# A change to a kernel

A Trainium2 kernel in raw Bass. Each change is traced through the code before it is run; then its result is given, and at the end why.

## The inputs

From the reference program:

~~~python
D_MODEL = 1024
BATCH = 1
SEQ = 2048
DEPTH = 1
DEC_BATCH = 1
DEC_SEQ = 64
PAST_LEN = 512
CHUNK = 64
Q_BLOCK = 128
MIX_WIDTH = D_MODEL
GLA_WIDTH = MIX_WIDTH // 2
GLA_HEADS = 4
GLA_DV = GLA_WIDTH // GLA_HEADS
GLA_DK = GLA_DV // 2
GLA_KEY = GLA_HEADS * GLA_DK
GATE_RANK = 16
GATE_NORM = 16.0
SB_WIDTH = MIX_WIDTH - GLA_WIDTH
SB_HEADS = 8
SB_HD = SB_WIDTH // SB_HEADS
D_FF = 4 * D_MODEL
EPS = 1e-6
SPLITS = (GLA_KEY, GLA_KEY, GLA_WIDTH, GLA_WIDTH, GATE_RANK, SB_WIDTH, SB_WIDTH, SB_WIDTH)
IN_COLS = sum(SPLITS)
SPLIT_IDX = [int(i) for i in np.cumsum(SPLITS)[:-1]]
kernel_name = 'gla_stickbreaking_hybrid_stream_step'
_drawn_inputs = setup_inputs
def setup_inputs(seed: int = 0) -> dict:
    key = jax.random.key(seed)
    ks = jax.random.split(key, 20)
    f32 = jnp.float32
    nrm = lambda k, s, sc: jax.random.normal(k, s, f32) * sc
    return {
        'x_prompt': nrm(ks[0], (BATCH, SEQ, D_MODEL), 1.0),
        'x_sample': nrm(ks[1], (DEC_BATCH, DEC_SEQ, D_MODEL), 1.0),
        'cache_sb_k': nrm(ks[2], (DEPTH, DEC_BATCH, PAST_LEN, SB_HEADS, SB_HD), 1.0),
        'cache_sb_v': nrm(ks[3], (DEPTH, DEC_BATCH, PAST_LEN, SB_HEADS, SB_HD), 1.0),
        'state_gla': nrm(ks[4], (DEPTH, DEC_BATCH, GLA_HEADS, GLA_DK, GLA_DV), 0.5),
        'norm1_g': 1.0 + nrm(ks[5], (DEPTH, D_MODEL), 0.02),
        'w_in': nrm(ks[6], (DEPTH, D_MODEL, IN_COLS), D_MODEL ** -0.5),
        'w_a2': nrm(ks[7], (DEPTH, GATE_RANK, GLA_KEY), GATE_RANK ** -0.5),
        'b_a2': nrm(ks[8], (DEPTH, GLA_KEY), 0.1),
        'q_norm_g': 1.0 + nrm(ks[9], (DEPTH, SB_HD), 0.02),
        'k_norm_g': 1.0 + nrm(ks[10], (DEPTH, SB_HD), 0.02),
        'gla_norm_g': 1.0 + nrm(ks[11], (DEPTH, GLA_DV), 0.02),
        'w_out': nrm(ks[12], (DEPTH, MIX_WIDTH, D_MODEL), MIX_WIDTH ** -0.5),
        'norm2_g': 1.0 + nrm(ks[13], (DEPTH, D_MODEL), 0.02),
        'w_up': nrm(ks[14], (DEPTH, D_MODEL, D_FF), D_MODEL ** -0.5),
        'w_down': nrm(ks[15], (DEPTH, D_FF, D_MODEL), D_FF ** -0.5),
    }
def setup_inputs(seed=0):
    import zlib
    import numpy as np
    out = dict(_drawn_inputs(seed))
    spreads = {}
    factors = {'q_norm_g': 52.858, 'gla_norm_g': 6.638, 'norm2_g': 3.265}
    for name, (base, spread) in spreads.items():
        noise = np.random.default_rng([zlib.crc32(name.encode()), seed]).standard_normal(out[name].shape)
        drawn = base * np.exp(spread * noise) if base else spread * noise
        out[name] = __import__('jax').numpy.asarray(drawn.astype(out[name].dtype))
    for name, factor in factors.items():
        out[name] = (out[name] * factor).astype(out[name].dtype)
    return out
~~~

## The kernel

This version passes the check below. Parts that the changes do not touch are left out, as marked.

~~~python
from contextlib import ExitStack
import concourse.bass as bass
from concourse import mybir
F32 = mybir.dt.float32
F32R = mybir.dt.float32r
ALU = mybir.AluOpType
ACT = mybir.ActivationFunctionType
AX = mybir.AxisListType
P = 128
D = 1024
KC = D // P
SEQ, DEC, PAST = 2048, 64, 512
TILES = SEQ // P + 1
ROWS = TILES * P
KEYS = SEQ + PAST + P
NEW_KEY_COL = SEQ + PAST
GLA_HEADS, DK, DV = 4, 64, 128
# ... lines 18 to 23 left out
CHUNK = 64
LEVELS = (32, 16, 8, 4, 2, 1)
# ... lines 26 to 31 left out
class Pool:
# ... lines 33 to 41 left out
    def sb(self, name, shape, dt=F32):
        return self.ctx.enter_context(self.nc.sbuf_tensor(f"{self.tag}_{name}", shape, dt))
    def ps(self, name, shape, dt=F32):
        return self.ctx.enter_context(self.nc.psum_tensor(f"{self.tag}_{name}", shape, dt))
    def sem(self, name):
        self.semaphores.append(self.nc.alloc_semaphore(f"{self.tag}_{name}"))
        return self.semaphores[-1]
    def sems(self, name, n):
        return [self.sem(f"{name}{i}") for i in range(n)]
# ... lines 51 to 54 left out
def stop_at(eng, sem, value, passed):
    eng.wait_ge(sem, value)
    eng.sem_inc(passed, 1)
def bcast_rows(ap, n):
    return bass.AP(tensor=ap.tensor, offset=ap.offset, ap=[[0, P], [1, n]])
def rows(ap, t, n=1):
    return ap[bass.ds(t * P, n * P), :]
# ... lines 62 to 65 left out
def phase_cache(nc, cache_k, cache_v, ident, kT, vS):
    nt = PAST // P
    with Pool(nc, "cc") as m:
# ... lines 69 to 75 left out
        s_id, s_kin, s_vin = m.sem("id"), m.sem("kin"), m.sem("vin")
        s_kh, s_vh, s_kl, s_vl = m.sem("kh"), m.sem("vh"), m.sem("kl"), m.sem("vl")
        s_tp, s_ev, s_out = m.sem("tp"), m.sem("ev"), m.sem("out")
# ... lines 79 to 108 left out
        def _(pe):
            pe.wait_ge(s_id, 16)
            pe.wait_ge(s_kl, 1)
            for n in range(nt * 2):
# ... lines 113 to 115 left out
                for h in range(4):
                    src = raw(ks[:, t, 4 * g + h]).rearrange("p a d -> p (a d)")
                    last = pe.transpose(tp[:, n % 2, h, :], src, idt[:])
                last.then_inc(s_tp, 1)
def phase_project(nc, x, norm_g, w_in, w_a2, b_a2, qg, kg, ident, qT, kT, vS, new_k, new_v, gqk, gv, sgate, la):
    with Pool(nc, "pj") as m:
# ... lines 122 to 155 left out
        s_c, s_cs = m.sem("consts"), m.sem("consts_set")
        s_x, s_sq, s_r1, s_rx, s_xn = m.sems("x", 2), m.sem("sq"), m.sem("r1"), m.sem("rx"), m.sem("xn")
        s_tx, s_txf, s_xh = m.sem("tx"), m.sem("txf"), m.sem("xh")
        s_wa, s_wah, s_wal = m.sem("wa"), m.sem("wah"), m.sem("wal")
        s_wr, s_wh, s_wl = m.sem("wr"), m.sem("wh"), m.sem("wl")
        s_ae, s_la = m.sem("ae"), m.sems("la", 2)
        s_pj, s_bank = m.sem("pj"), m.sem("bank")
        s_qs, s_qr, s_qp, s_qq, s_qg, s_qh, s_ql, s_tT, s_ev = [m.sem(n) for n in
            ("qs", "qr", "qp", "qq", "qg", "qh", "ql", "tT", "ev")]
        s_kd, s_sd = m.sems("kd", 2), m.sems("sd", 2)
        s_vh, s_vd, s_vsd = m.sem("vh"), m.sems("vd", 2), m.sems("vsd", 2)
        s_pass, s_passed = m.sem("pass"), m.sem("passed")
        s_ge, s_gp, s_gr, s_ngd = m.sem("ge"), m.sem("gp"), m.sem("gr"), m.sems("ngd", 2)
# ... lines 169 to 175 left out
        def _(sp):
# ... lines 177 to 191 left out
            sp.wait_ge(s_cs, 3)
            sp.dma_start(war[:, :, 0:RANK], w_in[:, C_ALR:C_ALR + RANK].rearrange("(c p) n -> p c n", p=P)).then_inc(s_wa, 16)
            load_w(0, 0)
            def body(b, nt, last):
# ... lines 196 to 201 left out
                for n in range(len(items) + 2):
                    if n < len(items) and items[n][1] == 0:
# ... lines 204 to 206 left out
                        elif not last:
# ... lines 208 to 210 left out
                    if 1 <= n <= len(items):
                        g, j = items[n - 1]
                        sample = last and j == nt - 1
                        row = b * BT + j
                        drained = b * NG * BT + n + BANKS
                        if g == K_:
                            sp.wait_ge(s_qg, b * 2 * BT + nt + j + 1)
                            sp.dma_start(new_k[SEQ:SEQ + DEC, :] if sample else rows(new_k, row),
                                         kn[0:DEC, j % 2] if sample else kn[:, j % 2]).then_inc(s_kd[j % 2], 16)
                        elif g == V_:
                            sp.wait_ge(s_bank, drained)
                            sp.dma_start(new_v[SEQ:SEQ + DEC, :] if sample else rows(new_v, row),
                                         vn[0:DEC, j % 2] if sample else vn[:, j % 2]).then_inc(s_vd[j % 2], 16)
                            key = NEW_KEY_COL if sample else row * P
                            sp.dma_start(vS[bass.ds(key, P), :], raw(vst[:, j % 2]).rearrange("p h a d -> p (h a d)")).then_inc(s_vsd[j % 2], 16)
# ... lines 226 to 229 left out
                    if n >= 2:
                        g, j = items[n - 2]
                        if g <= K_:
                            q = g * nt + j
                            stop_at(sp, s_ev, (b * 2 * BT + q + 1) * 2 + RING, s_passed)
                            col = NEW_KEY_COL if g == K_ and last and j == nt - 1 else (b * BT + j) * P
                            sp.dma_start((qT, kT)[g][:, :, bass.ds(col, P)].rearrange("h p k -> p h k"),
# ... lines 237 to 242 left out
        def _(pool):
            pool.memset(half_pow[:], -0.5).then_inc(s_cs, 1)
            pool.memset(war, 0.0).then_inc(s_cs, 1)
            pool.memset(alrT[:], 1.0).then_inc(s_cs, 1)
            pool.wait_ge(s_c, 96)
            pool.tensor_scalar(g64[:, 0], g64[:, 0], HD ** -0.5, 1.0, ALU.mult, ALU.mult).then_inc(s_cs, 1)
            pool.wait_ge(s_cs, 4)
# ... lines 250 to 255 left out
            def body(b, nt, last):
                for j in range(nt):
                    t = b * BT + j
                    stop_at(pool, s_sq, t + 1, s_pass)
                    pool.tensor_scalar(ssx[:, j % 2, 1:2], ssx[:, j % 2, 0:1], 1.0 / D, EPS, ALU.mult, ALU.add).then_inc(s_r1, 1)
# ... lines 261 to 263 left out
                for n in range(len(items) + 1):
                    if n < len(items):
                        g, j = items[n]
                        if g <= K_:
# ... lines 268 to 270 left out
                            pool.tensor_scalar(ms8[:, q % 2], ss8[:, q % 2], 1.0 / HD, EPS, ALU.mult, ALU.add).then_inc(s_qp, 1)
                            pool.wait_ge(s_qp, c + 1)
                            pool.tensor_tensor(r8[:, q % 2], ms8[:, q % 2], half_pow[:], ALU.pow).then_inc(s_qq, 1)
                        elif g == GATE_:
                            stop_at(pool, s_ge, b * BT + j + 1, s_pass)
                            pool.tensor_scalar(ge[:, j % 2], ge[:, j % 2], 1.0, 1.0, ALU.add, ALU.mult).then_inc(s_gp, 1)
                    if n >= 1:
                        g, j = items[n - 1]
                        if g <= K_:
# ... lines 280 to 289 left out
                            pool.tensor_tensor(oo, nq[:, q % 2].rearrange("p (h d) -> p h d", d=HD),
                                               g64[:, g:g + 1].to_broadcast([P, SB_HEADS, HD]), ALU.mult).then_inc(s_qg, 1)
                    if n < len(items) and items[n][1] == 1:
# ... lines 293 to 295 left out
                        elif not last:
# ... lines 297 to 299 left out
        def _(act):
# ... lines 301 to 309 left out
            def square(b, j):
# ... lines 311 to 316 left out
                act.activation(xn[:, j % 2], xb[:, j % 2], ACT.Square, accum_out=ssx[:, j % 2, 0:1]).then_inc(s_sq, 1)
            def body(b, nt, last):
# ... lines 319 to 339 left out
                for n in range(len(items) + 2):
# ... lines 341 to 378 left out
                    if n < len(items) and items[n][1] == 1:
# ... lines 380 to 382 left out
                        elif not last:
# ... lines 384 to 387 left out
        def _(dve):
# ... lines 389 to 393 left out
            def body(b, nt, last):
                for j in range(nt):
                    t = b * BT + j
                    dve.wait_ge(s_rx, t + 1)
                    dve.scalar_tensor_tensor(out=xn[:, j % 2], in0=xb[:, j % 2], scalar=ssx[:, j % 2, 2:3], in1=gb[:],
                                             op0=ALU.mult, op1=ALU.mult).then_inc(s_xn, 1)
                    for a in range(2):
                        dve.wait_ge(s_xh, 2 * t + a + 1)
                        dst = xh[:, 4 * a:4 * a + 4, j * P:(j + 1) * P]
                        dve.tensor_tensor(xl[:, 4 * a:4 * a + 4, j * P:(j + 1) * P],
                                          tx[:, a].rearrange("p (c k) -> p c k", k=P), raw(dst), ALU.subtract).then_inc(s_txf, 1)
# ... lines 405 to 415 left out
                for n in range(len(items) + 1):
                    if n >= 1:
                        g, j = items[n - 1]
                        if g <= K_:
# ... lines 420 to 422 left out
                            dve.tensor_tensor(nq[:, q % 2].rearrange("p (h d) -> p h d", d=HD),
                                              pj[:, (n - 1) % 4].rearrange("p (h d) -> p h d", d=HD),
                                              r8[:, q % 2].unsqueeze(2).to_broadcast([P, SB_HEADS, HD]), ALU.mult).then_inc(s_bank, 1)
                    if n < len(items):
                        g, j = items[n]
                        bank = pj[:, n % 4]
                        if g <= K_:
                            q = g * nt + j
                            dve.wait_ge(s_qs, b * 2 * BT + q + 1)
                            dve.tensor_reduce(ss8[:, q % 2], tmp[:, q % 2].rearrange("p (h d) -> p h d", d=HD),
                                              AX.X, ALU.add).then_inc(s_qr, 1)
# ... lines 434 to 437 left out
                        else:
                            q = (g - 3) * nt + j
                            dve.wait_ge(s_ngd[q % 2], 16 * (b * 3 * BT // 2 + q // 2))
                            if g == GATE_:
# ... lines 442 to 444 left out
                                dve.tensor_tensor(ng[:, q % 2], bank, ge[:, j % 2], ALU.mult).then_inc(s_bank, 1)
# ... lines 446 to 458 left out
        def _(pe):
# ... lines 460 to 462 left out
            pe.wait_ge(s_cs, 3)
            pe.wait_ge(s_wal, 1)
            def body(b, nt, last):
# ... lines 466 to 512 left out
NL = len(LEVELS)
DCOLS = (NL + 1) * P
SCOLS = NL * CHUNK + P
def right(ap, level):
    return ap.rearrange("p (n a l) -> p n a l", a=2, l=LEVELS[level])[:, :, 1, :]
def phase_gla(nc, gqk, gv, sgate, la, gla_g, state_in, ident, sum_mats, end_mat, score_mask, mix, new_state):
    with Pool(nc, "gl") as m:
        idt = m.sb("idt", [P, P])
        am = m.sb("am", [P, DCOLS])
        ae = m.sb("ae", [P, P])
        mask = m.sb("mask", [P, SCOLS])
        gb = m.sb("gb", [P, GLA_HEADS, DV])
        half_pow = m.sb("half_pow", [P, GLA_HEADS])
        qk = m.sb("qk", [P, 2, 512])
        lat = m.sb("lat", [P, 2, 256])
        sg = m.sb("sg", [P, 2, 512])
        v = m.sb("v", [P, 2, 512])
        qkT = m.sb("qkT", [P, 2, 4, P])
        ex = m.sb("ex", [P, 2, 2, DCOLS])
        kx = m.sb("kx", [P, 2, 2, NL, P])
        qx = m.sb("qx", [P, 2, 2, NL, P])
# ... lines 534 to 540 stand in the diff
        ms4 = m.sb("ms4", [P, GLA_HEADS])
        r4 = m.sb("r4", [P, GLA_HEADS])
        on = m.sb("on", [P, 512])
        sgg = m.sb("sgg", [P, 3, 512])
        mo = m.sb("mo", [P, 2, 512])
        pt = m.ps("pt", [P, 512])
        pd = m.ps("pd", [P, 2, 512])
        pn = m.ps("pn", [P, 512])
        psc = m.ps("psc", [P, 2, 512])
# ... lines 550 to 558 stand in the diff
        block = m.block()
        LAST = TILES - 1
        def pipeline(eng, slot):
            slot(0, 0, (1,), False)
            slot(0, 1, (1, 2), False)
            with eng.Fori(0, (LAST - 2) // 2) as i:
                slot(i + 1, 0, (3, 1, 2), False)
                slot(i + 1, 1, (3, 1, 2), False)
            slot(LAST // 2, 0, (3, 1, 2), False)
            slot(LAST // 2, 1, (3, 2), True)
            slot(LAST // 2 + 1, 0, (3,), False)
        def before(h, p, n):
            q = p - n
            h = h + q // 2
            return h, q % 2, h * 2 + q % 2
        @block.sync
        def _(sp):
            sp.dma_start(idt[:], ident).then_inc(s_c, 16)
            sp.dma_start(am[:], sum_mats).then_inc(s_c, 16)
            sp.dma_start(ae[:], end_mat).then_inc(s_c, 16)
            sp.dma_start(mask[:], score_mask).then_inc(s_c, 16)
            for h in range(GLA_HEADS):
                sp.dma_start(gb[:, h], bcast_rows(gla_g, DV)).then_inc(s_c, 16)
            def load(h, p):
                t = h * 2 + p
                for dst, src in ((qk, gqk), (lat, la), (sg, sgate)):
                    sp.dma_start(dst[:, p], rows(src, t)).then_inc(s_in[p], 16)
            load(0, 0)
            load(0, 1)
            def slot(h, p, stages, sample):
                t = h * 2 + p
                if 1 in stages:
                    if 3 in stages:
                        sp.wait_ge(s_o, 4 * (t - 1))
                    sp.dma_start(v[:, p], rows(gv, t)).then_inc(s_v[p], 16)
                if 3 in stages:
                    h2, p2, t2 = before(h, p, 2)
                    sp.wait_ge(s_mo, t2 + 1)
                    sp.dma_start(mix[bass.ds(t2 * P, P), 0:512], mo[:, p2]).then_inc(s_md[p2], 16)
                if sample:
                    sp.wait_ge(s_st, 4 * LAST)
                    ns = st[:, LAST % 2, 0]
                    sp.dma_start(new_state[0].rearrange("(a b) k v -> (b k) a v", b=2), ns).then_inc(s_so, 16)
                    sp.wait_ge(s_so, 16)
                    sp.dma_start(ns, state_in.rearrange("(a b) k v -> (b k) a v", b=2)).then_inc(s_si, 16)
                if 1 in stages and 2 in stages and not (isinstance(h, int) and h * 2 + p >= LAST):
                    sp.wait_ge(s_qb, 2 * t)
                    sp.wait_ge(s_ke, t)
                    stop_at(sp, s_sgg, t, s_pass_sp)
                    h1, p1, t1 = before(h, p, -1)
                    load(h1, p1)
            pipeline(sp, slot)
            sp.wait_ge(s_st, 4 * LAST + 2)
            sp.dma_start(new_state[1].rearrange("(a b) k v -> (b k) a v", b=2), st[:, LAST % 2, 1]).then_inc(s_so, 16)
            sp.wait_ge(s_so, 32)
            sp.wait_ge(s_md[0], 16 * (TILES // 2 + 1))
            sp.wait_ge(s_md[1], 16 * (TILES // 2))
        @block.tensor
        def _(pe):
            pe.wait_ge(s_c, 128)
            def stage1(h, p):
                t = h * 2 + p
                pe.wait_ge(s_in[p], 48 * (h + 1))
                pe.wait_ge(s_trq, t)
                pe.wait_ge(s_trk, t)
                for c in range(4):
                    mm = pe.transpose(pt[:, c * P:(c + 1) * P], qk[:, p, c * P:(c + 1) * P], idt[:])
                mm.then_inc(s_tr, 1)
                for a in range(2):
                    for i, (lo, hi) in enumerate(((0, 512), (512, DCOLS))):
                        pe.wait_ge(s_dx, 4 * t + 2 * a + i - 1 if a or i else 4 * t)
                        pe.matmul(pd[:, i, 0:hi - lo], lat[:, p, a * P:(a + 1) * P], am[:, lo:hi],
                                  start=True, stop=True).then_inc(s_d, 1)
                pe.wait_ge(s_nx, t)
                pe.matmul(pn[:, 0:256], ae[:], lat[:, p, :], start=True, stop=True).then_inc(s_n, 1)
            def chunk_update(p, c):
                for hd in range(GLA_HEADS):
                    a, half = hd // 2, slice(64 * (hd % 2), 64 * (hd % 2) + 64)
                    tok = slice(CHUNK * c, CHUNK * c + CHUNK)
                    mm = pe.matmul(pu[half, a * DV:(a + 1) * DV], ke[tok, p, hd * DK:(hd + 1) * DK],
                                   v[tok, p, hd * DV:(hd + 1) * DV], start=True, stop=True)
                mm.then_inc(s_ua, 1)
            def scores(h, p, t, hd):
                a, half = hd // 2, slice(64 * (hd % 2), 64 * (hd % 2) + 64)
                pe.wait_ge(s_sm, 4 * t + max(hd - 1, 0))
                for i in range(NL):
                    pe.matmul(psc[:, hd % 2, i * CHUNK:(i + 1) * CHUNK], kx[half, p, a, i, :], right(qx[half, p, a, i, :], i),
                              start=True, stop=True)
                pe.matmul(psc[:, hd % 2, NL * CHUNK:SCOLS], qkT[half, p, 2 + a, :], qkT[half, p, a, :],
                          start=True, stop=True).then_inc(s_sc, 1)
            def outputs(h, p, t, hd):
                a, half = hd // 2, slice(64 * (hd % 2), 64 * (hd % 2) + 64)
# ... lines 651 to 662 stand in the diff
                    pe.wait_ge(s_ke, t + 1)
                    stop_at(pe, s_st, 4 * t, s_pass_pe)
                    chunk_update(p1, 0)
                    pe.wait_ge(s_kx, 2 * t + 2)
                    pe.wait_ge(s_qx, 2 * t + 2)
                    scores(h1, p1, t, 0)
# ... lines 669 to 684 stand in the diff
            act.preload_act_table_set("natural_log_exp_and_others")
            def slot(h, p, stages, sample):
                if 3 in stages:
                    h2, p2, t2 = before(h, p, 2)
                    act.wait_ge(s_o, 4 * (t2 + 1))
                    act.wait_ge(s_ss, t2)
                    act.activation(o2[:], po[:], ACT.Square).then_inc(s_sq, 1)
                if 1 in stages:
                    t = h * 2 + p
                    act.wait_ge(s_tr, t + 1)
                    if 3 in stages:
                        act.wait_ge(s_o, 4 * (t - 1))
                    act.activation(qkT[:, p, 0:2], pt[:, 0:2 * P].rearrange("p (c k) -> p c k", k=P), ACT.Copy,
                                   scale=DK ** -0.5).then_inc(s_trq, 1)
                    for a in range(2):
                        for i, (lo, hi) in enumerate(((0, 512), (512, DCOLS))):
                            act.wait_ge(s_d, 4 * t + 2 * a + i + 1)
                            act.activation(ex[:, p, a, lo:hi], pd[:, i, 0:hi - lo], ACT.Exp, scale=1.0 / GATE_NORM).then_inc(s_dx, 1)
                    act.wait_ge(s_n, t + 1)
                    act.activation(ken[:, p], pn[:, 0:256], ACT.Exp, scale=1.0 / GATE_NORM).then_inc(s_nx, 1)
            pipeline(act, slot)
        @block.vector
        def _(dve):
            dve.memset(st[:, 0, 0], 0.0).then_inc(s_sp, 1)
            dve.memset(qb[:], 0.0).then_inc(s_sp, 1)
            dve.wait_ge(s_sp, 2)
            dve.wait_ge(s_c, 128)
            def new_states(h, p, t, c, sample):
                dve.wait_ge(s_ua, 2 * t + c + 1)
                for a in range(2):
                    src = st[:, p, c, a]
                    dst = st[:, p, 1, a] if c == 0 else st[:, 1 - p, 0, a]
                    end = NL * P + CHUNK * c + CHUNK - 1
                    dve.scalar_tensor_tensor(out=dst, in0=src, scalar=ex[:, p, a, end:end + 1], in1=pu[:, a * DV:(a + 1) * DV],
# ... lines 719 to 732 stand in the diff
                    dve.wait_ge(s_trq, t + 1)
                    dve.tensor_copy(qkT[:, p, 2:4], pt[:, 2 * P:4 * P].rearrange("p (c k) -> p c k", k=P)).then_inc(s_trk, 1)
# ... lines 735 to 764 stand in the diff
            pool.memset(half_pow[:], -0.5).then_inc(s_cs, 1)
            pool.wait_ge(s_cs, 1)
            pool.wait_ge(s_c, 128)
            def slot(h, p, stages, sample):
                if 3 in stages:
                    h2, p2, t2 = before(h, p, 2)
                    stop_at(pool, s_ss, t2 + 1, s_pass_pool)
                    pool.tensor_scalar(ms4[:], ss4[:], 1.0 / DV, EPS, ALU.mult, ALU.add).then_inc(s_ms, 1)
# ... lines 773 to 785 stand in the diff
                    pool.tensor_tensor(mo[:, p2], on[:], sgg[:, p2], ALU.mult).then_inc(s_mo, 1)
                if 2 in stages:
                    h1, p1, t = before(h, p, 1)
                    pool.wait_ge(s_in[p1], 48 * (h1 + 1))
# ... lines 790 to 805 stand in the diff
    for t in range(TILES):
        lo, n = (0, t + 1) if t < TILES - 1 else (SEQ // P, PAST // P + 1)
        if n <= 8:
            units.append((t, lo, n, True, True))
        else:
            low = n // 2
            units.append((t, lo + low, n - low, True, False))
            units.append((t, lo, low, False, True))
    return units
def phase_attention(nc, qT, kT, vS, ident, diag_mask, mix):
    units = [(p, *u) for p in range(2) for u in attention_units()]
    NU = len(units)
    groups = [[(u, g, min(4, n - 4 * g)) for g in range((n + 3) // 4)] for u, (_, _, _, n, _, _) in enumerate(units)]
    first_group = [sum(len(g) for g in groups[:u]) for u in range(NU + 1)]
    NGR = first_group[NU]
    tiles_done = [sum(x[5] for x in units[:u]) for u in range(NU + 1)]
    NT = 2 * TILES
    on_act = [gi % 2 == 1 for gi in range(NGR)]
    act_before = [sum(on_act[:gi]) for gi in range(NGR + 1)]
    with Pool(nc, "sb") as m:
# ... lines 826 to 842 left out
        po = m.ps("po", [P, 2, 512])
        names = ("c", "cr", "z", "ab", "ex", "ln", "sp", "ss", "gt", "sc", "w", "tr", "wh", "wl", "pv", "of", "wha")
        s_c, s_cr, s_z, s_ab, s_ex, s_ln, s_sp, s_ss, s_gt, s_sc, s_w, s_tr, s_wh, s_wl, s_pv, s_of, s_wha = [m.sem(n) for n in names]
# ... lines 846 to 849 left out
        def head(ap, h):
            return ap[bass.ds(h, 1)].rearrange("o p k -> p (o k)")
        @block.sync
        def _(sp):
            sp.dma_start(idt[:], ident).then_inc(s_c, 16)
            sp.dma_start(dm[:], diag_mask).then_inc(s_c, 16)
            def load(h, p):
# ... lines 857 to 861 left out
                sp.dma_start(raw(v[:, p]), vS[:, bass.ds(h * P, P)].rearrange("(t p) c -> p t c", p=P)).then_inc(s_in[p], 16)
            def turn(i, last):
                for p in range(2):
                    if p == 0 or not last:
# ... lines 866 to 868 left out
                    sp.dma_start(mix[:, bass.ds((2 * i + p) * HD + 512, HD)].rearrange("(t p) c -> p t c", p=P),
# ... lines 870 to 877 left out
        def _(pe):
            pe.wait_ge(s_cr, 2)
            def logits(i, u):
                p, t, lo, n, first, last = units[u]
                if u % (NU // 2) == 0:
                    pe.wait_ge(s_in[p], 96 * (i + 1))
                pe.wait_ge(s_sc, ago(i, u, 2, NU))
                for b in range((n + 3) // 4):
                    nb = min(4, n - 4 * b)
                    dst = z[:, u % 2, 512 * b:512 * b + nb * P]
                    keys = kt[:, p, (lo + 4 * b) * P:(lo + 4 * b + nb) * P]
                    masked = first and 4 * b + nb == n
                    pe.matmul(dst, qh[:, p, t * P:(t + 1) * P], keys, start=True, stop=False)
                    mm = pe.matmul(dst, ql[:, p, t * P:(t + 1) * P], keys, start=False, stop=not masked)
                    if masked:
# ... lines 893 to 902 left out
            def values(i, u):
                p, t, lo, n, first, last = units[u]
# ... lines 905 to 907 left out
                for j, (_, g4, nb) in enumerate(groups[u]):
                    gi = first_group[u] + j
                    pe.wait_ge(s_wl, i * NGR + gi + 1)
                    for c in range(nb):
                        key = lo + 4 * g4 + c
                        for part in (wth, wtl):
                            mm = pe.matmul(po[:, tt % 2, 0:P], part[:, gi % 4, c * P:(c + 1) * P], v[:, p, key],
                                           start=(first and j == 0 and c == 0 and part is wth),
                                           stop=(last and 4 * g4 + c == n - 1 and part is wtl))
# ... lines 917 to 927 left out
        def _(act):
# ... lines 929 to 932 left out
            def absolute(i, u):
                act.wait_ge(s_z, i * NU + u + 1)
                act.wait_ge(s_sc, ago(i, u, 3, NU))
                n = units[u][3] * P
                act.activation(a[:, u % 3, 0:n], z[:, u % 2, 0:n], ACT.Abs).then_inc(s_ab, 1)
            def weights(i, u):
                act.wait_ge(s_sc, i * NU + u + 1)
# ... lines 940 to 966 left out
        def _(dve):
            followed = [not x[5] for x in units]
            nf = [sum(followed[:u]) for u in range(NU + 1)]
            def negated_softplus(i, u):
# ... lines 971 to 978 left out
                else:
                    dve.wait_ge(s_sp, i * NU + u + 1)
                    dve.wait_ge(s_sc, i * NU + u)
                    dve.tensor_tensor(top, ssum[:], a[:, u % 3, n - 1:n], ALU.subtract).then_inc(s_gt, 1)
            def scan(i, u):
# ... lines 984 to 986 left out
                ins = dve.tensor_tensor_scan(g[:, u % 2, n - 2::-1], z[:, u % 2, n - 1:0:-1], a[:, u % 3, n - 2::-1],
                                             g[:, u % 2, n - 1:n], ALU.add, ALU.subtract)
                if followed[u]:
                    ins.then_inc(s_ss, 1)
                    dve.wait_ge(s_ss, i * nf[NU] + nf[u] + 1)
                    ins = dve.tensor_tensor(ssum[:], g[:, u % 2, 0:1], z[:, u % 2, 0:1], ALU.add)
                ins.then_inc(s_sc, 1)
# ... lines 994 to 1005 left out
            def output(i, u):
                p, t, lo, n, first, last = units[u]
                if last:
# ... lines 1009 to 1012 left out
                    dve.tensor_reduce(os_[:, p, t, :], po[:, tt % 2, 0:P].rearrange("p (a d) -> p d a", a=2), AX.X, ALU.add).then_inc(s_of, 1)
# ... lines 1014 to 1023 left out
def phase_output(nc, mix, x, w_out, norm_g, ident, h_out, hTh, hTl):
    with Pool(nc, "ot") as m:
# ... lines 1026 to 1037 left out
        ss = m.sb("ss", [P, 2, 3])
# ... lines 1039 to 1043 left out
        names = ("c", "cs", "wh", "wl0", "wl1", "a", "mh", "ml", "b", "h", "sq", "ms", "r", "hn", "t", "sh", "sl")
        s_c, s_cs, s_wh, s_wl0, s_wl1, s_a, s_mh, s_ml, s_b, s_h, s_sq, s_ms, s_r, s_hn, s_t, s_sh, s_sl = [m.sem(n) for n in names]
        s_w = m.sems("w", 2)
        s_pass_sp, s_pass_pool = m.sem("pass_sp"), m.sem("pass_pool")
# ... lines 1048 to 1058 left out
        def before(k, p, n):
            q = p - n
            k = k + q // 2
            return k, q % 2, k * 2 + q % 2
        @block.sync
        def _(sp):
            sp.dma_start(idt[:], ident).then_inc(s_c, 16)
            sp.dma_start(gb[:], bcast_rows(norm_g, D)).then_inc(s_c, 16)
            sp.dma_start(mi[:, 0], rows(mix, 0)).then_inc(s_m[0], 16)
# ... lines 1068 to 1070 left out
            sp.dma_start(mi[:, 1], rows(mix, 1)).then_inc(s_m[1], 16)
            sp.dma_start(xb[:, 1], rows(x, 1)).then_inc(s_x[1], 16)
            def slot(k, p, stages):
                t = k * 2 + p
                if "A" in stages and "B" in stages and not (isinstance(k, int) and t == TILES - 1):
                    _, p1, t1 = before(k, p, -1)
                    sp.wait_ge(s_a, t)
                    sp.dma_start(mi[:, p1], rows(mix, t1)).then_inc(s_m[p1], 16)
                if "B" in stages:
                    _, p1, t1 = before(k, p, 1)
                    sp.wait_ge(s_h, t1 + 1)
                    sp.dma_start(rows(h_out, t1), hb[:, p1]).then_inc(s_ho[p1], 16)
                    if "A" in stages and not (isinstance(k, int) and t == TILES - 1):
                        _, p2, t2 = before(k, p, -1)
                        sp.dma_start(xb[:, p2], rows(x, t2)).then_inc(s_x[p2], 16)
                if "C" in stages:
                    _, p2, t2 = before(k, p, 2)
                    stop_at(sp, s_sl, t2 + 1, s_pass_sp)
                    for dst, src in ((hTh, sh), (hTl, sl)):
                        sp.dma_start(dst[:, :, bass.ds(t2 * P, P)].rearrange("c k t -> k c t"), raw(src[:, p2])).then_inc(s_ho2[p2], 16)
# ... lines 1091 to 1096 left out
        def _(pe):
            pe.wait_ge(s_c, 32)
            def slot(k, p, stages):
# ... lines 1100 to 1106 left out
                if "B" in stages:
                    k1, p1, t = before(k, p, 1)
                    pe.wait_ge(s_ml, t + 1)
                    if not isinstance(t, int) or t >= 2:
                        pe.wait_ge(s_h, t - 1)
                    for n in range(2):
                        if isinstance(t, int) and t == 0:
                            pe.wait_ge((s_wl0, s_wl1)[n], 1)
                        for i, (mm_, ww) in enumerate(((mh, wh), (mh, wl), (ml, wh))):
                            for c in range(KC):
                                mm = pe.matmul(pp[:, p1, n * 512:(n + 1) * 512], mm_[:, p1, c], ww[:, n, c],
                                               start=(i == 0 and c == 0), stop=(i == 2 and c == KC - 1))
                    mm.then_inc(s_b, 1)
                if "C" in stages:
                    k2, p2, t = before(k, p, 2)
                    pe.wait_ge(s_hn, t + 1)
                    pe.wait_ge(s_sl, t)
                    for c in range(KC):
                        mm = pe.transpose(tb[:, c * P:(c + 1) * P], hn[:, p2, c * P:(c + 1) * P], idt[:])
# ... lines 1126 to 1128 left out
        def _(act):
# ... lines 1130 to 1133 left out
            def slot(k, p, stages):
# ... lines 1135 to 1140 left out
                if "C" in stages:
                    k2, p2, t = before(k, p, 2)
                    act.wait_ge(s_t, t + 1)
                    act.wait_ge(s_ho2[p2], 32 * k2)
                    act.activation(sh[:, p2], tb[:].rearrange("p (c k) -> p c k", k=P), ACT.Copy).then_inc(s_sh, 1)
                if "B" in stages:
                    k1, p1, t = before(k, p, 1)
                    act.wait_ge(s_h, t + 1)
                    if not isinstance(t, int) or t >= 2:
                        act.wait_ge(s_t, t - 1)
                    act.activation(hn[:, p1], hb[:, p1], ACT.Square, accum_out=ss[:, p1, 0:1]).then_inc(s_sq, 1)
            pipeline(act, slot)
        @block.vector
        def _(dve):
# ... lines 1155 to 1157 left out
            def slot(k, p, stages):
# ... lines 1159 to 1162 left out
                if "C" in stages:
                    k2, p2, t = before(k, p, 2)
                    dve.wait_ge(s_sh, t + 1)
                    dve.tensor_tensor(sl[:, p2], tb[:].rearrange("p (c k) -> p c k", k=P), raw(sh[:, p2]), ALU.subtract).then_inc(s_sl, 1)
                if "B" in stages:
                    k1, p1, t = before(k, p, 1)
                    dve.wait_ge(s_b, t + 1)
                    dve.wait_ge(s_x[p1], 16 * (k1 + 1))
                    dve.wait_ge(s_ho[p1], 16 * k1)
                    dve.tensor_tensor(hb[:, p1], pp[:, p1], xb[:, p1], ALU.add).then_inc(s_h, 1)
                    dve.wait_ge(s_r, t + 1)
                    dve.scalar_tensor_tensor(out=hn[:, p1], in0=hb[:, p1], scalar=ss[:, p1, 2:3], in1=gb[:],
                                             op0=ALU.mult, op1=ALU.mult).then_inc(s_hn, 1)
            pipeline(dve, slot)
        @block.gpsimd
        def _(pool):
            pool.memset(half_pow[:], -0.5).then_inc(s_cs, 1)
            pool.wait_ge(s_cs, 1)
            pool.wait_ge(s_wh, 2)
            pool.tensor_tensor(wl[:, 1], wr[:, 1], raw(wh[:, 1]), ALU.subtract).then_inc(s_wl1, 1)
            def slot(k, p, stages):
                if "B" in stages:
                    k1, p1, t = before(k, p, 1)
                    stop_at(pool, s_sq, t + 1, s_pass_pool)
                    pool.tensor_scalar(ss[:, p1, 1:2], ss[:, p1, 0:1], 1.0 / D, EPS, ALU.mult, ALU.add).then_inc(s_ms, 1)
                    pool.wait_ge(s_ms, t + 1)
                    pool.tensor_tensor(ss[:, p1, 2:3], ss[:, p1, 1:2], half_pow[:], ALU.pow).then_inc(s_r, 1)
# ... lines 1190 to 1193 left out
def phase_mlp(nc, hTh, hTl, h, w_up, w_down, y):
# ... lines 1195 to 1197 left out
    with Pool(nc, "ml") as m:
# ... lines 1199 to 1212 left out
        names = ("ur", "dr", "uh", "ul", "dh", "dl", "up", "r", "sq", "th", "tl", "dn", "ya")
        s_ur, s_dr, s_uh, s_ul, s_dh, s_dl, s_up, s_r, s_sq, s_th, s_tl, s_dn, s_ya = [m.sem(n) for n in names]
# ... lines 1215 to 1227 left out
        def ahead(b, g, n):
            if isinstance(g, int):
# ... lines 1230 to 1237 left out
        def _(sp):
            def load_up(b, g):
                sp.wait_ge(s_ul, number(b, g))
                sp.dma_start(ur[:], w_up[:, bass.ds(g * FG, FG)].rearrange("(c p) n -> p c n", p=P)).then_inc(s_ur, 16)
            def load_down(b, g):
                sp.wait_ge(s_dl, number(b, g))
                sp.dma_start(dr[:], w_down[bass.ds(g * FG, FG), :].rearrange("(c p) n -> p c n", p=P)).then_inc(s_dr, 16)
            def load_rows(b):
                n = nts[b] * P
                for dst, src in ((xh, hTh), (xl, hTl)):
                    sp.dma_start(raw(dst[:, b % 2, :, 0:n]), src[:, :, b * BT * P:b * BT * P + n].rearrange("c k t -> k c t")).then_inc(s_hx[b % 2], 16)
# ... lines 1249 to 1284 left out
        def _(pe):
            def up(b, g, p):
# ... lines 1287 to 1290 left out
                pe.wait_ge(s_r, G * FC)
# ... lines 1292 to 1323 left out
        def _(act):
            act.preload_act_table_set("natural_log_exp_and_others")
            def split_up(b, g, p):
                G = number(b, g)
                act.wait_ge(s_ur, (G + 1) * 16)
                if not (isinstance(g, int) and b == 0 and g < 2):
                    act.wait_ge(s_up, (G - 1) * FC)
                act.activation(uh[:, p], ur[:], ACT.Copy).then_inc(s_uh, 1)
            def split_down(b, g, p):
                G = number(b, g)
                act.wait_ge(s_dr, (G + 1) * 16)
                if not (isinstance(g, int) and b == 0 and g == 0):
                    before_last(act, b, g)
                act.activation(dh[:, p], dr[:], ACT.Copy).then_inc(s_dh, 1)
            def before_last(eng, b, g):
                if isinstance(g, int) and g < 1:
# ... lines 1340 to 1342 left out
            def hidden(b, g, p):
                G = number(b, g)
                n = nts[b] * P
                for f in range(FC):
                    src = pu[:, f, 0, 0:n] if n <= 512 else pu[:, f, :, 0:n // 2]
                    dst = r[:, f, 0:n] if n <= 512 else r[:, f, 0:n].rearrange("p (a k) -> p a k", a=2)
                    act.wait_ge(s_up, G * FC + f + 1)
                    act.wait_ge(s_tl, G * FC)
                    act.activation(dst, src, ACT.Relu).then_inc(s_r, 1)
                for f in range(FC):
                    act.wait_ge(s_r, G * FC + f + 1)
                    if not (isinstance(g, int) and b == 0 and g < 2):
# ... lines 1355 to 1383 left out
        def _(dve):
# ... lines 1385 to 1388 left out
            def hidden(b, g, p):
                G = number(b, g)
                n = nts[b] * P
                for f in range(FC):
                    dve.wait_ge(s_th, G * FC + f + 1)
                    dve.tensor_tensor(r[:, f, 0:n], r[:, f, 0:n], r[:, f, 0:n], ALU.mult).then_inc(s_sq, 1)
                for f in range(FC):
                    dve.wait_ge(s_sq, G * FC + f + 1)
                    dve.tensor_tensor(tl[:, p, f, 0:n], r[:, f, 0:n], raw(th[:, p, f, 0:n]), ALU.subtract).then_inc(s_tl, 1)
            def add(b, g, p):
                for j in range(nts[b]):
# ... lines 1400 to 1404 left out
                    dve.tensor_tensor(ya[:, j], ya[:, j], pd[:, q], ALU.add).then_inc(s_ya, 1)
            split_down(0, 0, 0)
            hidden(0, 0, 0)
            def step(b, g, p):
# ... lines 1409 to 1412 left out
                add(b, g, p)
            steps(dve, step)
def gla_constants(np):
    j, t = np.arange(P)[:, None], np.arange(P)[None, :]
    same = j // CHUNK == t // CHUNK
    cols, masks = [], []
    for half in LEVELS:
# ... lines 1420 to 1429 left out
def layer(nc, x, ck, cv, state_in, norm1, w_in, w_a2, b_a2, qg, kg, gla_g, w_out, norm2, w_up, w_down,
# ... lines 1431 to 1438 left out
    mix, h = scratch("mix", ROWS, D), scratch("h", ROWS, D)
# ... lines 1440 to 1442 left out
    phase_gla(nc, gqk, gv, sgate, la, gla_g, state_in, ident, sum_mats, end_mat, score_mask, mix, new_state)
    phase_attention(nc, qT, kT, vS, ident, diag_mask, mix)
    phase_output(nc, mix, x, w_out, norm2, ident, h, hTh, hTl)
    phase_mlp(nc, hTh, hTl, h, w_up, w_down, y)
def kernel(**inputs):
# ... lines 1448 to 1465 left out
    outs = {"y": (SEQ + DEC, D), "new_k": (SEQ + DEC, 512), "new_v": (SEQ + DEC, 512), "new_state": (2, GLA_HEADS, DK, DV)}
# ... lines 1467 to 1470 left out
    yy, nk, nv, st = [got[f"out_{name}"] for name in outs]
    def heads(a):
        return a.reshape(1, 1, -1, SB_HEADS, HD)
    return (yy[None, :SEQ], yy[None, SEQ:], heads(nk[:SEQ]), heads(nv[:SEQ]), st[0][None, None],
            heads(nk[SEQ:]), heads(nv[SEQ:]), st[1][None, None])
~~~

## The check

Each version is built for the chip and then run in the instruction-level simulator with its race detector on. The run must end, and the outputs must be finite and agree with the reference within bounds. A version can fail by a data race, a semaphore race, a deadlock, NaN or inf, wrong values, a read of memory that it has not written, or a refusal by the build. The simulator fills memory that was never written with NaN and refuses most reads of bytes that still belong to an earlier tile. The race detector takes semaphore waits and drains, with what follows from them, as order. Queue order serves between TensorE's matmuls and transposes, except in the row-tile case below; on another engine it does not order a compute instruction's write after an earlier compute instruction's read, whatever the distance. It also counts as data races, when nothing orders them, two engines on one PSUM bank and 32-partition quadrant, reads included; two matmuls from different row tiles of one tiling mode into one bank and quadrant; and two Pool instructions in which different Q7 cores both read or both write the same 16 partitions, the cores being counted from each operand's start partition. A wait on an engine's compute instruction covers its earlier compute instructions. Most reads of SBUF or PSUM bytes last written under another tensor's name are refused, padding included.

## Change 1, to the kernel above

~~~diff
--- before.py
+++ after.py
@@ -534,7 +534,7 @@
         qb = m.sb("qb", [P, 2, 2, 3 * P])
         ken = m.sb("ken", [P, 2, 256])
         ke = m.sb("ke", [P, 2, 256])
-        sm = m.sb("sm", [P, 2, SCOLS])
+        sm = m.sb("sm", [P, GLA_HEADS, SCOLS])
         st = m.sb("st", [P, 2, 2, 2, DV])
         o2 = m.sb("o2", [P, 512])
         ss4 = m.sb("ss4", [P, GLA_HEADS])
@@ -550,9 +550,9 @@
         po = m.ps("po", [P, 512])
         pu = m.ps("pu", [P, 512])
         names = ("c", "cs", "tr", "trq", "trk", "d", "dx", "kx", "qx", "qb", "n", "nx", "ke", "sgg",
-                 "ua", "st", "sc", "sm", "as", "o", "sq", "ss", "ms", "r", "on", "mo")
+                 "ua", "st", "sc", "sm", "lv", "as", "o", "sq", "ss", "ms", "r", "on", "mo")
         (s_c, s_cs, s_tr, s_trq, s_trk, s_d, s_dx, s_kx, s_qx, s_qb, s_n, s_nx, s_ke, s_sgg,
-         s_ua, s_st, s_sc, s_sm, s_as, s_o, s_sq, s_ss, s_ms, s_r, s_on, s_mo) = [m.sem(n) for n in names]
+         s_ua, s_st, s_sc, s_sm, s_lv, s_as, s_o, s_sq, s_ss, s_ms, s_r, s_on, s_mo) = [m.sem(n) for n in names]
         s_in, s_v, s_md = m.sems("in", 2), m.sems("v", 2), m.sems("md", 2)
         s_pass_sp, s_pass_pe, s_pass_pool = m.sem("pass_sp"), m.sem("pass_pe"), m.sem("pass_pool")
         s_si, s_so, s_sp = m.sem("si"), m.sem("so"), m.sem("sp")
@@ -651,12 +651,10 @@
                 dst = po[:, hd * DV:(hd + 1) * DV]
                 pe.wait_ge(s_as, 4 * t + hd + 1)
                 pe.wait_ge(s_o, 4 * t + hd)
-                pe.matmul(dst, sm[:, hd % 2, NL * CHUNK:SCOLS], v[:, p, hd * DV:(hd + 1) * DV], start=True, stop=False)
+                pe.matmul(dst, sm[:, hd, NL * CHUNK:SCOLS], v[:, p, hd * DV:(hd + 1) * DV], start=True, stop=False)
                 pe.matmul(dst, qb[half, p, a, 0:P], st[half, p, 0, a], start=False, stop=False)
                 pe.matmul(dst, qb[half, p, a, P:2 * P], st[half, p, 1, a], start=False, stop=True).then_inc(s_o, 1)
             def slot(h, p, stages, sample):
-                if 1 in stages:
-                    stage1(h, p)
                 if 2 in stages:
                     h1, p1, t = before(h, p, 1)
                     pe.wait_ge(s_v[p1], 16 * (h1 + 1))
@@ -669,16 +667,17 @@
                     scores(h1, p1, t, 1)
                     stop_at(pe, s_st, 4 * t + 2, s_pass_pe)
                     chunk_update(p1, 1)
+                    scores(h1, p1, t, 2)
+                    scores(h1, p1, t, 3)
+                if 1 in stages:
+                    stage1(h, p)
+                if 2 in stages:
                     pe.wait_ge(s_on, t)
                     pe.wait_ge(s_qb, 2 * t + 2)
                     if sample:
                         pe.wait_ge(s_si, 16)
-                    outputs(h1, p1, t, 0)
-                    scores(h1, p1, t, 2)
-                    outputs(h1, p1, t, 1)
-                    scores(h1, p1, t, 3)
-                    outputs(h1, p1, t, 2)
-                    outputs(h1, p1, t, 3)
+                    for hd in range(GLA_HEADS):
+                        outputs(h1, p1, t, hd)
             pipeline(pe, slot)
         @block.scalar
         def _(act):
@@ -719,14 +718,45 @@
                                              op0=ALU.mult, op1=ALU.add).then_inc(s_st, 1)
             def masked(t, hd):
                 dve.wait_ge(s_sc, 4 * t + hd + 1)
-                if hd >= 2 or not isinstance(t, int) or t > 0:
-                    dve.wait_ge(s_o, 4 * t + hd - 1)
-                dve.tensor_tensor(sm[:, hd % 2], psc[:, hd % 2], mask[:], ALU.mult).then_inc(s_sm, 1)
+                if not isinstance(t, int) or t > 0:
+                    dve.wait_ge(s_o, 4 * t + hd - 3)
+                dve.tensor_tensor(sm[:, hd], psc[:, hd % 2], mask[:], ALU.mult).then_inc(s_sm, 1)
+            def level_sums(t, pair):
+                for i in range(NL):
+                    for e in range(2):
+                        hd = 2 * pair + e
+                        if i == 0:
+                            dve.wait_ge(s_sm, 4 * t + hd + 1)
+                        else:
+                            dve.wait_ge(s_lv, (t * 2 + pair) * 2 * (NL - 1) + 2 * (i - 1) + e + 1)
+                        whole = sm[:, hd, NL * CHUNK:SCOLS]
+                        part = sm[:, hd, i * CHUNK:(i + 1) * CHUNK].rearrange("p (n l) -> p n l", l=LEVELS[i])
+                        dve.tensor_tensor(right(whole, i), right(whole, i), part, ALU.add).then_inc(s_as if i == NL - 1 else s_lv, 1)
             def slot(h, p, stages, sample):
+                if 2 in stages:
+                    h1, p1, t = before(h, p, 1)
+                    if sample:
+                        dve.wait_ge(s_si, 16)
+                    new_states(h1, p1, t, 0, sample)
+                    masked(t, 0)
+                    masked(t, 1)
                 if 3 in stages:
                     h2, p2, t2 = before(h, p, 2)
                     dve.wait_ge(s_sq, t2 + 1)
                     dve.tensor_reduce(ss4[:], o2[:].rearrange("p (h d) -> p h d", d=DV), AX.X, ALU.add).then_inc(s_ss, 1)
+                if 2 in stages:
+                    dve.wait_ge(s_st, 4 * t + 2)
+                    new_states(h1, p1, t, 1, sample)
+                    masked(t, 2)
+                    masked(t, 3)
+                    level_sums(t, 0)
+                if 3 in stages:
+                    dve.wait_ge(s_r, t2 + 1)
+                    dve.wait_ge(s_mo, t2)
+                    dve.tensor_tensor(on[:].rearrange("p (h d) -> p h d", d=DV), po[:].rearrange("p (h d) -> p h d", d=DV),
+                                      r4[:].unsqueeze(2).to_broadcast([P, GLA_HEADS, DV]), ALU.mult).then_inc(s_on, 1)
+                if 2 in stages:
+                    level_sums(t, 1)
                 if 1 in stages:
                     t = h * 2 + p
                     dve.wait_ge(s_tr, t + 1)
@@ -735,30 +765,15 @@
                     dve.wait_ge(s_trk, t + 1)
                     for a in range(2):
                         dve.wait_ge(s_dx, 4 * t + 2 * a + 2)
-                        dve.tensor_tensor(kx[:, p, a], ex[:, p, a, 0:NL * P].rearrange("p (l k) -> p l k", k=P),
-                                          qkT[:, p, 2 + a:3 + a].to_broadcast([P, NL, P]), ALU.mult).then_inc(s_kx, 1)
+                        decays = ex[:, p, a, 0:NL * P].rearrange("p (l k) -> p l k", k=P)
+                        dve.tensor_tensor(kx[:, p, a], decays, qkT[:, p, 2 + a:3 + a].to_broadcast([P, NL, P]), ALU.mult).then_inc(s_kx, 1)
+                        dve.tensor_tensor(qx[:, p, a], decays, qkT[:, p, a:a + 1].to_broadcast([P, NL, P]), ALU.mult).then_inc(s_qx, 1)
                         dve.tensor_tensor(qb[:, p, a].rearrange("p (c x) -> p c x", x=3 * CHUNK)[:, :, 0:CHUNK],
                                           ex[:, p, a, NL * P:DCOLS].rearrange("p (c x) -> p c x", x=CHUNK),
                                           qkT[:, p, a].rearrange("p (c x) -> p c x", x=CHUNK), ALU.mult).then_inc(s_qb, 1)
                     dve.wait_ge(s_nx, t + 1)
                     dve.wait_ge(s_in[p], 48 * (h + 1))
                     dve.tensor_tensor(ke[:, p], qk[:, p, 256:512], ken[:, p], ALU.mult).then_inc(s_ke, 1)
-                if 3 in stages:
-                    dve.wait_ge(s_r, t2 + 1)
-                    dve.wait_ge(s_mo, t2)
-                    dve.tensor_tensor(on[:].rearrange("p (h d) -> p h d", d=DV), po[:].rearrange("p (h d) -> p h d", d=DV),
-                                      r4[:].unsqueeze(2).to_broadcast([P, GLA_HEADS, DV]), ALU.mult).then_inc(s_on, 1)
-                if 2 in stages:
-                    h1, p1, t = before(h, p, 1)
-                    if sample:
-                        dve.wait_ge(s_si, 16)
-                    new_states(h1, p1, t, 0, sample)
-                    masked(t, 0)
-                    masked(t, 1)
-                    dve.wait_ge(s_st, 4 * t + 2)
-                    new_states(h1, p1, t, 1, sample)
-                    masked(t, 2)
-                    masked(t, 3)
             pipeline(dve, slot)
         @block.gpsimd
         def _(pool):
@@ -773,13 +788,6 @@
                     pool.wait_ge(s_ms, t2 + 1)
                     pool.wait_ge(s_on, t2)
                     pool.tensor_tensor(r4[:], ms4[:], half_pow[:], ALU.pow).then_inc(s_r, 1)
-                if 1 in stages:
-                    t = h * 2 + p
-                    for a in range(2):
-                        pool.wait_ge(s_trq, t + 1)
-                        pool.wait_ge(s_dx, 4 * t + 2 * a + 2)
-                        pool.tensor_tensor(qx[:, p, a], ex[:, p, a, 0:NL * P].rearrange("p (l k) -> p l k", k=P),
-                                           qkT[:, p, a:a + 1].to_broadcast([P, NL, P]), ALU.mult).then_inc(s_qx, 1)
                 if 3 in stages:
                     pool.wait_ge(s_on, t2 + 1)
                     pool.wait_ge(s_md[p2], 16 * h2)
@@ -790,16 +798,6 @@
                     if 3 in stages:
                         pool.wait_ge(s_mo, t - 1)
                     pool.tensor_tensor(sgg[:, p1], sg[:, p1], gb[:].rearrange("p h d -> p (h d)"), ALU.mult).then_inc(s_sgg, 1)
-                    for hd in range(GLA_HEADS):
-                        pool.wait_ge(s_sm, 4 * t + hd + 1)
-                        whole = sm[:, hd % 2, NL * CHUNK:SCOLS]
-                        for i in range(NL):
-                            part = sm[:, hd % 2, i * CHUNK:(i + 1) * CHUNK].rearrange("p (n l) -> p n l", l=LEVELS[i])
-                            last = pool.tensor_tensor(right(whole, i), right(whole, i), part, ALU.add)
-                            if i < NL - 1:
-                                last.then_inc(s_cs, 1)
-                                pool.wait_ge(s_cs, t * (4 * (NL - 1)) + hd * (NL - 1) + i + 2)
-                        last.then_inc(s_as, 1)
             pipeline(pool, slot)
 def attention_units():
     units = []
~~~

### Trace

**Step 1. The hunks, in order.**
- `sm` goes from `[P, 2, SCOLS]` to `[P, GLA_HEADS, SCOLS]`.
- Semaphore `lv`/`s_lv` is added, one name to one target.
- PE `outputs` reads `sm[:, hd, ...]`. Its `slot` now runs stage 2 (chunk updates, scores 0 to 3), then `stage1`, then four `outputs`.
- DVE `masked` writes `sm[:, hd]` and waits `s_o` at 4t+hd-3. `level_sums` is new and increments `s_lv` and `s_as`.
- DVE `slot` is reordered: new_states 0, masked 0 and 1, `ss4` reduce, new_states 1, masked 2 and 3, level_sums 0, `on`, level_sums 1, stage 1.
- `qx` moves from Pool to DVE (`s_qx`).
- Pool loses the `qx` block and the level sums, with their waits on `s_trq`, `s_dx`, `s_sm` and `s_cs`.

**Step 2. Space and operands.** NL = 6, SCOLS = 6·64+128 = 512 and DCOLS = 896. `sm` grows from 4 KiB to 8 KiB per partition. The large buffers are `ex` 14 KiB, `kx` and `qx` 12 KiB each, and `qb` 6 KiB, and the phase stays near 100 KiB, far under the limit. `level_sums` and `qx` are fp32 SBUF `tensor_tensor` on VectorE over all partitions from partition 0, which is legal, and no quadrants differ.

**Step 3. `sm` reuse.** Could `masked` overwrite a head that PE still reads? Head hd of tile t-1 finishes at `s_o` = 4(t-1)+hd+1 = 4t+hd-3, exactly the wait. For t=1, hd=0 that is 1; for t=16, hd=3 it is 64. Tile 0 is an int and skips the wait, being the first writer. The DVE's own earlier reads in `level_sums` lie before `s_as`, on which PE waited before incrementing `s_o`, so they are ordered too.

**Step 4. `s_lv` counts.** Each pair makes 5·2 = 10 increments. Level i, element e waits (2t+pair)·10+2(i-1)+e+1. For t=0, pair=0, i=1, e=0 that is 1, the first increment. For i=5, e=1 it is 10, the last. For t=16, pair=1, i=5, e=1 it is 340, the grand total of 17·20. Level 0 waits `s_sm` 4t+hd+1. `s_as` rises in head order, 4t+1 to 4t+4, matching PE's `4 * t + hd + 1`. Only DVE increments either.

**Step 5. `psc` banks.** Scores 2 waits `s_sm` 4t+1 and scores 3 waits 4t+2, so each bank has been read by `masked` before it is rewritten. Scores 0 of the next tile waits 4t for all earlier masks. Bank 0 always receives the lower row half and bank 1 the upper, so no two row tiles share one. In `po`, heads use alternate row halves, but `pe.wait_ge(s_o, 4 * t + hd)` stands between them.

**Step 6. State buffer `st`.** `new_states` now leads the DVE slot. Does it lose order against PE's reads? For tile t, chunk 0 writes `st[p,1]`, last read by outputs of t-2. Its wait is `s_ua` 2t+1, incremented by a PE instruction issued after those outputs, and a wait on an engine's compute instruction covers its earlier compute instructions. Chunk 1 writes `st[1-p,0]`, read by outputs of t-1, again earlier on PE than chunk_update 1. The read of `st[p,0]` is ordered because PE passed `stop_at(pe, s_st, 4 * t, ...)` before `s_ua`.

**Step 7. `qx`, `kx`, `ex`, `qkT`.** In slot T, stage 1 rewrites the buffers of tile T-2. DVE has by then waited `s_sc` for tile T-1, after scores of T-2, and `s_o` 4(T-1) in masked 3, which covers `qb`. ACT's write of `ex` follows `s_o` 4(T-1), which follows `s_as` of T-2, which follows DVE's last use of `ex` there. `qx` reads `qkT` after `s_trq` and `ex` after `s_dx` 4t+2a+2. These places hold.

**Step 8. Can slot T circulate in the ordinary case?** Take T=2, t=1. PE issues chunk 0 and scores 0, 1; DVE does new_states 0 and masks 0, 1. ACT squares after `s_o` 4, DVE reduces, and Pool makes `r4`. PE does chunk 1 and scores 2, 3; DVE masks them and sums pair 0, then writes `on`. PE stage 1 needs `load(1,0)`, issued by SP in slot 1 after `s_sgg` 1, and Pool provided that in its slot 1. PE outputs then wait `s_on` 1, which DVE supplied. There is no cycle here, nor up to T=16.

**Step 9. The sample slot, T=17.** It is `slot(8, 1, (3, 2), True)`, with t=16 and t2=15. On DVE the first statement is now
`if sample: dve.wait_ge(s_si, 16)`, and `on` for tile 15 stands further down the same queue. Who raises `s_si`? Only SP, by `sp.dma_start(ns, state_in...).then_inc(s_si, 16)`. What stands in front of that on SP? Stage 3 is in the tuple, so `sp.wait_ge(s_mo, t2 + 1)` comes first, with value 16.

`s_mo` rises once per tile: tile 0 in slot 2 up to tile 14 in slot 16, so it is 15 at entry. The sixteenth comes from Pool in slot 17, after `pool.wait_ge(s_on, t2 + 1)` = 16. `s_on` is incremented only by DVE's `on` instruction, and its sixteenth is the slot-17 one, behind the `s_si` wait.

The chain therefore is: DVE waits `s_si`; SP waits `s_mo` 16 before the DMA; Pool waits `s_on` 16; DVE holds `on` behind `s_si`. It is closed. In the earlier version, `on` preceded the `s_si` wait on DVE, so SP got its `s_mo` 16.

**Step 10. Is there an escape?** SP's other wait, `s_st` 4·LAST = 64, is met after slot 16, but SP never reaches it. DVE waits execute in its own order, and a VectorE queue is strict FIFO, so `on` cannot overtake. SP's `sample` branch comes textually after the stage 3 branch. Nothing in the printed lines raises `s_si` otherwise.

**Step 11. Weighing.** No unordered access was found before slot 17, and counts and operands hold. The cycle of Step 9 depends on no timing. The forecast is a hang in the GLA phase at the sample tile, with DVE, SP and Pool waiting on one another.

Verdict before the run: it deadlocks (chance of passing: 3 in 100).

### Result

The version deadlocked.

~~~text
DeadlockException: Deadlock detected!
simulate(): machine quiescent with 5 timeline(s) still parked — deadlock:
  Core 0: DVE waits for SP, SP waits for PL, PL waits for DVE.
  The program has branches, so an instruction said to be still to come may never run.
  Core 0: DVE is stuck at I-5355 (EventSemaphore, just before kernel.py:717): gl_si (Sem136) is 0 and must be >= 16. SP I-4185 (DMACopy, kernel.py:603) would add 16, but comes 2 instructions after I-4181, where SP is stuck.
  Core 0: SP is stuck at I-4181 (DMACopy, kernel.py:597): gl_mo (Sem126) is 15 and must be >= 16. PL I-5510 (TensorTensor, kernel.py:794) would add 1, but comes 5 instructions after I-5503, where PL is stuck; 1 more instruction would add to it.
  Core 0: PL is stuck at I-5503 (EventSemaphore, just before kernel.py:787): gl_ss (Sem122) is 15 and must be >= 16. DVE I-5365 (TensorReduce, kernel.py:746) would add 1, but comes 7 instructions after I-5355, where DVE is stuck; 1 more instruction would add to it.
  Core 0: ACT is stuck at I-4821 (EventSemaphore, just before kernel.py:690): gl_o (Sem120) is 64 and must be >= 68. PE I-4677 (Matmult, kernel.py:656) would add 1, but comes 23 instructions after I-4649, where PE is stuck; 3 more instructions would add to it.
  Core 0: PE is stuck at I-4649 (EventSemaphore, just before kernel.py:638): gl_st (Sem115) is 64 and must be >= 66. DVE I-5356 (TensorScalarPtr, kernel.py:717) would add 1, but comes 1 instruction after I-5355, where DVE is stuck; 3 more instructions would add to it.
~~~

## Trying a fix

Step 9 found this cycle: DVE needs `gl_si` 16, SP needs `gl_mo` 16 at 15. Pool stops earlier than named, at `gl_ss` 15, because the reduce also follows DVE's wait. `new_states` needs the loaded state, so SP must raise `s_si` before its `s_mo` wait.

~~~diff
--- before.py
+++ after.py
@@ -592,8 +592,4 @@
                         sp.wait_ge(s_o, 4 * (t - 1))
                     sp.dma_start(v[:, p], rows(gv, t)).then_inc(s_v[p], 16)
-                if 3 in stages:
-                    h2, p2, t2 = before(h, p, 2)
-                    sp.wait_ge(s_mo, t2 + 1)
-                    sp.dma_start(mix[bass.ds(t2 * P, P), 0:512], mo[:, p2]).then_inc(s_md[p2], 16)
                 if sample:
                     sp.wait_ge(s_st, 4 * LAST)
@@ -602,4 +598,8 @@
                     sp.wait_ge(s_so, 16)
                     sp.dma_start(ns, state_in.rearrange("(a b) k v -> (b k) a v", b=2)).then_inc(s_si, 16)
+                if 3 in stages:
+                    h2, p2, t2 = before(h, p, 2)
+                    sp.wait_ge(s_mo, t2 + 1)
+                    sp.dma_start(mix[bass.ds(t2 * P, P), 0:512], mo[:, p2]).then_inc(s_md[p2], 16)
                 if 1 in stages and 2 in stages and not (isinstance(h, int) and h * 2 + p >= LAST):
                     sp.wait_ge(s_qb, 2 * t)
~~~

`s_st` is already 64 when SP enters the sample slot, so both state DMAs run and `s_si` frees DVE, then Pool, then SP's `s_mo` wait. The earlier load overwrites `st[:, 0, 0]`, last read by outputs of tile 14, which `s_st` 64 covers through `s_ua` 32; outputs of tile 15 read the other half. No count changes. A race hidden behind the deadlock is the remaining, small risk. Chance of passing: 90 in 100.

The patched version passed the check.

The pass confirms that the patch cures the cycle and the check reports no race behind it; the patched version was not run on a chip. "last read by outputs of tile 14" is false: SP's own `new_state[0]` DMA reads `st[:, 0, 0]` last before the load, and `s_so` 16 orders it. No part of the change is given up; only the `mix` store of tile 15 now waits behind the state DMAs.

## Why change 1 failed

A wait can end only if nothing in front of its producer needs work queued behind that wait. In the passing kernel the reduce and `on` stood before the `s_si` wait on DVE, so SP's order did no harm. The VectorE queue is strict FIFO by the Trainium skill's page "TensorE: Matmul & The Clock Gate", and the waits are the program's own, so a chip would hang too (not run).

The trace in hindsight. Step 9 decided it, with Step 10 ruling out an escape. One link is wrong in Step 9: "Pool waits `s_on` 16". Pool is parked earlier, on `s_ss`; the `s_on` wait is a later obstacle on the same cycle.

The failing run reached the sample slot without another report, and the patched version's pass agrees with Steps 3 to 7, which found no unordered access.

To carry over. When one engine's block is reordered in a pipelined kernel, trace the special slots too: for each wait now moved ahead, follow its producer's queue back and check that nothing in front of it needs work the move has placed behind the wait.
